# A change to a kernel

A Trainium2 kernel in raw Bass. Each change is traced through the code before it is run; then its result is given, and at the end why.

## The inputs

From the reference program:

~~~python
D_MODEL = 1024
BATCH = 1
SEQ = 1024
DEPTH = 1
DEC_BATCH = 8
DEC_SEQ = 8
PAST_LEN = 4096
PAGE_SIZE = 128
N_HEADS = 8
HEAD_DIM = 64
N_KV_HEADS = 2
GROUP = N_HEADS // N_KV_HEADS
ATTN_DIM = N_HEADS * HEAD_DIM
KV_DIM = N_KV_HEADS * HEAD_DIM
N_IDX_HEADS = 4
IDX_DIM = 64
TOPK_MAX = 256
CONV_DIM = D_MODEL - ATTN_DIM
CONV_WIDTH = 3
MIX_DIM = ATTN_DIM + CONV_DIM
D_FF = 2816
PLE_DIM = 256
ROPE_THETA = 10000.0
RMS_EPS = 1e-6
Q_BLOCK = 128
_SPLITS = (ATTN_DIM, KV_DIM, KV_DIM, N_IDX_HEADS * IDX_DIM, IDX_DIM, N_IDX_HEADS, CONV_DIM, CONV_DIM, CONV_DIM)
PROJ_DIM = ATTN_DIM + 2 * KV_DIM + N_IDX_HEADS * IDX_DIM + IDX_DIM + N_IDX_HEADS + 3 * CONV_DIM
kernel_name = 'hybrid_dsa_shortconv_macaron_step'
_drawn_inputs = setup_inputs
def setup_inputs(seed: int = 0) -> dict:
    key = jax.random.key(seed)
    ks = jax.random.split(key, 32)
    f32 = jnp.float32
    n_pages = PAST_LEN // PAGE_SIZE
    n_pool = (DEC_BATCH * n_pages * 5) // 4
    def nrm(k, shape, scale):
        return jax.random.normal(k, shape, f32) * scale
    def gain(k, shape):
        return 1.0 + 0.05 * jax.random.normal(k, shape, f32)
    page_table = jax.random.permutation(ks[0], n_pool)[:DEC_BATCH * n_pages].reshape(DEC_BATCH, n_pages).astype(jnp.int32)
    return {
        'x_prompt': nrm(ks[1], (BATCH, SEQ, D_MODEL), 1.0),
        'x_sample': nrm(ks[2], (DEC_BATCH, DEC_SEQ, D_MODEL), 1.0),
        'cache_k': nrm(ks[3], (DEPTH, n_pool, PAGE_SIZE, N_KV_HEADS, HEAD_DIM), 1.0),
        'cache_v': nrm(ks[4], (DEPTH, n_pool, PAGE_SIZE, N_KV_HEADS, HEAD_DIM), 1.0),
        'cache_idx_k': nrm(ks[5], (DEPTH, n_pool, PAGE_SIZE, IDX_DIM), 1.0),
        'state_conv': nrm(ks[6], (DEPTH, DEC_BATCH, CONV_WIDTH - 1, CONV_DIM), 1.0),
        'page_table': page_table,
        'p_prompt': nrm(ks[7], (DEPTH, BATCH, SEQ, PLE_DIM), 1.0),
        'p_sample': nrm(ks[8], (DEPTH, DEC_BATCH, DEC_SEQ, PLE_DIM), 1.0),
        'g_ffn1': gain(ks[9], (DEPTH, D_MODEL)),
        'w1_gate': nrm(ks[10], (DEPTH, D_MODEL, D_FF), D_MODEL ** -0.5),
        'w1_up': nrm(ks[11], (DEPTH, D_MODEL, D_FF), D_MODEL ** -0.5),
        'w1_down': nrm(ks[12], (DEPTH, D_FF, D_MODEL), D_FF ** -0.5),
        'g_mix': gain(ks[13], (DEPTH, D_MODEL)),
        'w_in': nrm(ks[14], (DEPTH, D_MODEL, PROJ_DIM), D_MODEL ** -0.5),
        'conv_w': nrm(ks[15], (DEPTH, CONV_WIDTH, CONV_DIM), CONV_WIDTH ** -0.5),
        'w_out': nrm(ks[16], (DEPTH, MIX_DIM, D_MODEL), MIX_DIM ** -0.5),
        'g_ffn2': gain(ks[17], (DEPTH, D_MODEL)),
        'w2_gate': nrm(ks[18], (DEPTH, D_MODEL, D_FF), D_MODEL ** -0.5),
        'w2_up': nrm(ks[19], (DEPTH, D_MODEL, D_FF), D_MODEL ** -0.5),
        'w2_down': nrm(ks[20], (DEPTH, D_FF, D_MODEL), D_FF ** -0.5),
        'g_ple': gain(ks[21], (DEPTH, D_MODEL)),
        'w_ple_gate': nrm(ks[22], (DEPTH, D_MODEL, D_MODEL), D_MODEL ** -0.5),
        'w_ple_proj': nrm(ks[23], (DEPTH, PLE_DIM, D_MODEL), PLE_DIM ** -0.5),
        'g_final': gain(ks[24], (D_MODEL,)),
    }
def setup_inputs(seed=0):
    import zlib
    import numpy as np
    out = dict(_drawn_inputs(seed))
    spreads = {}
    factors = {'g_ffn2': 3.735, 'g_ple': 7.362}
    for name, (base, spread) in spreads.items():
        noise = np.random.default_rng([zlib.crc32(name.encode()), seed]).standard_normal(out[name].shape)
        drawn = base * np.exp(spread * noise) if base else spread * noise
        out[name] = __import__('jax').numpy.asarray(drawn.astype(out[name].dtype))
    for name, factor in factors.items():
        out[name] = (out[name] * factor).astype(out[name].dtype)
    return out
~~~

## The kernel

This version passes the check below. Parts that the changes do not touch are left out, as marked.

~~~python
import numpy as np
import concourse.bass as bass
from concourse import mybir
from contextlib import ExitStack
f32, f32r, bf16, i32 = mybir.dt.float32, mybir.dt.float32r, mybir.dt.bfloat16, mybir.dt.int32
ALU, ACT, AX = mybir.AluOpType, mybir.ActivationFunctionType, mybir.AxisListType
D, FF = 1024, 2816
SEQ, NB, DT = 1024, 8, 8
T = SEQ + NB * DT
KT, FT = D // 128, FF // 128
PAIRS = FT // 2
PAST, PAGE = 4096, 128
PAGES = PAST // PAGE
NPOOL = NB * PAGES * 5 // 4
TOPK = 256
HALF = PAST // 2
HW = HALF + DT
NS = PAST + DT
CH = [(0, 364), (364, 362), (726, 362)]
N_IN, N_OUT, N_PLE = 21, 8, 8
T_K, T_Q, T_V, T_CONV = 3, 4, 8, 9
NEG = -3.0e38
STRUCK = -3.3e38
OFF = -float(2 ** 100)
W_READY = 16 + 1
DVE_LO = {4: 1, 7: 4}
POOL_LO = [kt for kt in range(KT) if kt not in DVE_LO.values()]
# ... lines 28 to 56 left out
def first_norm():
    for c in range(3):
        for m in range(KT):
            yield "down", c, m
        yield "sums", c, 0
        yield "spread", c, 0
        for kt in range(KT):
            yield "scale", c, kt
def program(nc, x_in, consts_in, ident_in, sel_in, wg_in, ptab_in, rope_in, w_gu, w_d, w_ring, w_pp,
            idx_pages, kv_pages, p_in, y_out, k_out, v_out, ik_out, conv_out, x_spill, idx_flat):
    ctx = ExitStack()
    with ctx:
        def at(name, shape, dt, offset):
            return nc.alloc_sbuf_tensor_at(name, shape, dt, offset=16512 + offset)
        def sem(name):
            return ctx.enter_context(nc.semaphore(name))
        ones = at("ones", [128, 128], f32, 0)
        consts = at("consts", [128, 64], f32, 512)
        eps = at("eps", [128, 1], f32, 768)
        zero = at("zero", [128, 1], f32, 800)
        ident = at("ident", [128, 2, 128], f32, 832)
        tri = ident[:, 1, :]
        sel = at("sel", [128, NB, 64], bf16, 1856)
        conv_st = at("conv_st", [128, 4, NB, 2], f32, 2880)
        iw = at("iw", [128, 9, 4], f32, 3136)
        conv_new = at("conv_new", [128, 4, 18], f32, 3296)
        ptab = at("ptab", [1, NB * PAGES], i32, 3584)
        m8 = at("m8", [128, 8], f32, 4608)
        mx = at("mx", [128, 2], f32, 4640)
        nb = at("nb", [128, 2], f32, 4672)
        rs = at("rs", [128, 2], f32, 4704)
        ri = at("ri", [128, 2], f32, 4736)
        mx9 = at("mx9", [64, 2, 9], f32, 4768)
        tau = at("tau", [128, 1], f32, 4864)
        cnt = at("cnt", [128, 8], f32, 4896)
        cstmp = at("cstmp", [128, 2, NB, 2], f32, 4928)
        wgt = at("wgt", [128, 2, 128], f32, 5056)
        x = at("x", [128, KT, T], f32, 6144)
        convf = at("convf", [128, 4, T], f32, 6144)
        tb = [at(f"tb{i}", [128, T], f32, 23552 + 4352 * i) for i in range(4)]
        attn = at("attn", [128, 4, T], f32, 23552)
        xn_hi = at("xn_hi", [128, KT, T], f32r, 40960)
        xn_lo = at("xn_lo", [128, KT, T], f32r, 75776)
        h_hi = at("h_hi", [128, 2, T], f32r, 135168)
        h_lo = at("h_lo", [128, 2, T], f32r, 143872)
        gu_hi = [at(f"gu_hi{s}", [128, 2, KT, 128], f32r, o) for s, o in enumerate((168960, 110592))]
# ... lines 103 to 111 left out
        sq_last = [at(f"sq_last{kt}", [128, T], f32, 152576 + 4352 * kt) for kt in range(KT)]
        sq = [sq_low, sq_high, sq_low, sq_high, sq_last]
        diag = at("diag", [128, 3, 128], f32, 206848)
        ssq = at("ssq", [128, T], f32, 208384)
        rstd = at("rstd", [128, 2, 2, 3], f32, 6080)
        wi_hi = [at(f"wi_hi{s}", [128, KT, 128], f32r, 110592 + 4096 * s) for s in range(2)]
        wi_lo = [at(f"wi_lo{s}", [128, KT, 128], f32r, 118784 + 4096 * s) for s in range(2)]
        wraw = [at(f"wraw{s}", [128, KT, 128], f32, 126976 + 4096 * s) for s in range(2)]
        rope = at("rope", [128, 2, T], f32, 135168)
        qT = at("qT", [128, 4, T], f32, 143872)
        kT = at("kT", [128, T], f32, 161280)
        iqT = at("iqT", [128, 2, T], f32, 165632)
        ikT = at("ikT", [128, T], f32, 174336)
        iwT = at("iwT", [128, T], f32, 187136)
        V = at("V", [128, 8, 128], f32, 178688)
        vT = at("vT", [128, T], f32, 182784)
        scores = at("scores", [128, 4608], f32, 187136)
        rl = at("rl", [128, 2, 512], f32, 205568)
        iqbd = at("iqbd", [128, 4, 64], f32, 209664)
        ikn = at("ikn", [128, 4, DT], f32, 210688)
        Wm = at("Wm", [128, 2, 64], f32, 210816)
        WT = at("WT", [128, 2, 128], f32, 211328)
        kn = at("kn", [128, NB * DT], f32, 212352)
        idxp = [at(f"idxp{s}", [128, 4, 512], f32, 40960 + 8192 * s) for s in range(2)]
        R = [at(f"R{s}", [128, 2, 512], f32, 57344 + 4096 * s) for s in range(2)]
        S0 = at("S0", [128, HW], f32, 65536)
        Wk = at("Wk", [128, HW], f32, 73760)
        eqb = at("eqb", [128, HW], bf16, 81984)
        cum = at("cum", [128, HW], f32, 86112)
        vals = at("vals", [128, TOPK], f32, 94336)
        valsB = at("valsB", [64, TOPK], f32, 95360)
        smask = at("smask", [128, HW], bf16, 96384)
        qbd = at("qbd", [128, NB, 64], f32, 100512)
        vn = at("vn", [DT, NB, 128], f32, 102560)
        Sx = [at("Sx0", [128, 1024], f32, 205568), at("Sx1", [128, 1024], f32, 40960)]
        PT = [at("PT0", [128, 8, 128], f32, 45056), at("PT1", [128, 8, 128], f32, 49152)]
        Sa = [at(f"Sa{s}", [64, NS], f32, 40960 + 16416 * s) for s in range(2)]
# ... lines 149 to 157 left out
        ps = ctx.enter_context(nc.psum_tensor("ps", [128, 8, 512], f32))
        gain = lambda k, kt: consts[:, k * KT + kt:k * KT + kt + 1]
        tap = lambda j, w: consts[:, 40 + 3 * j + w:41 + 3 * j + w]
        causal8 = consts[64:128, 52:60]
        def block_cols(b):
            o = 128 * (b * (b + 1) // 2)
            return scores[:, o:o + 128 * (b + 1)]
        x_loaded = [sem(f"x_loaded{c}") for c in range(3)]
        consts_loaded, sel_loaded, sel_ready, memset_done = sem("consts_loaded"), sem("sel_loaded"), sem("sel_ready"), sem("memset_done")
        sq_done, ssq_done, sums_done, rms_done, recip_done = sem("sq_done"), sem("ssq_done"), sem("sums_done"), sem("rms_done"), sem("recip_done")
        diag_done, spread_done, xnf_done, xn_hi_done = sem("diag_done"), sem("spread_done"), sem("xnf_done"), sem("xn_hi_done")
        xn_pool, xn_dve = sem("xn_pool"), sem("xn_dve")
        F = []
        for f in range(2):
            F.append({n: sem(f"ffn{f}_{n}") for n in (
                "gu_loaded", "d_loaded", "gu_hi_done", "gu_ready", "d_hi_done", "d_ready", "gate_done", "up_done",
                "silu_done", "hmul_done", "h_hi_done", "h_ready", "down_done", "acc_done")})
        idx_gathered, x_spilled, rope_loaded = sem("idx_gathered"), sem("x_spilled"), sem("rope_loaded")
        wi_loaded = [sem(f"wi_loaded{s}") for s in range(2)]
        wi_hi_done, wi_ready, z_done, z_free = sem("wi_hi_done"), sem("wi_ready"), sem("z_done"), sem("z_free")
        iw_out, iw_done, iw_copied = sem("iw_out"), sem("iw_done"), sem("iw_copied")
        rope_step, rope_dve = sem("rope_step"), sem("rope_dve")
        rope_pstep, rope_pool, conv_step, conv_done = sem("rope_pstep"), sem("rope_pool"), sem("conv_step"), sem("conv_done")
        idx_mm, idx_relu, idx_acc = sem("idx_mm"), sem("idx_relu"), sem("idx_acc")
        prep_zero, prep_dve, wt_done, wm_t, wm_ready = sem("prep_zero"), sem("prep_dve"), sem("wt_done"), sem("wm_t"), sem("wm_ready")
        kn_ready, qbd_zero, qbd_ready, s0_pad = sem("kn_ready"), sem("qbd_zero"), sem("qbd_ready"), sem("s0_pad")
        v_t, v_copied = sem("v_t"), sem("v_copied")
        idx_loaded = [sem(f"idx_loaded{s}") for s in range(2)]
        si_mm, si_relu, si_w, si_evac = sem("si_mm"), sem("si_relu"), sem("si_w"), sem("si_evac")
        top_step = sem("top_step")
        qk_done, smax_done, nb_done, exp_done, ri_done, norm_done = sem("qk_done"), sem("smax_done"), sem("nb_done"), sem("exp_done"), sem("ri_done"), sem("norm_done")
        tr_done, pt_done, pv_done, o_done, mask_ready = sem("tr_done"), sem("pt_done"), sem("pv_done"), sem("o_done"), sem("mask_ready")
        stop_step, smask_ready = sem("stop_step"), sem("smask_ready")
        kv_loaded = [sem(f"kv_loaded{s}") for s in range(3)]
        s_mm, s_evac, s_mx, s_nb, s_exp, s_ri, s_norm = sem("s_mm"), sem("s_evac"), sem("s_mx"), sem("s_nb"), sem("s_exp"), sem("s_ri"), sem("s_norm")
        s_tr, s_pt, s_pv, s_o = sem("s_tr"), sem("s_pt"), sem("s_pv"), sem("s_o")
        x_back, mix_hi, mixa_ready, mixc_ready, wo_added = [sem(f"x_back{j}") for j in range(4)], sem("mix_hi"), sem("mixa_ready"), sem("mixc_ready"), sem("wo_added")
        pe_loaded, pe_hi_done, pe_ready = sem("pe_loaded"), sem("pe_hi_done"), sem("pe_ready")
        pp_loaded = [sem(f"pp_loaded{s}") for s in range(2)]
        pp_hi_done, pp_ready = sem("pp_hi_done"), sem("pp_ready")
        pg_done, pj_done, sig_done, pmul_done, ple_done = sem("pg_done"), sem("pj_done"), sem("sig_done"), sem("pmul_done"), sem("ple_done")
        stored = sem("stored")
        y_stored = sem("y_stored")
        def wait(eng, s, v):
            if v > 0:
                eng.wait_ge(s, v)
        def x_final(eng, k, c, m):
            if k == 0:
                eng.wait_ge(x_loaded[c], 16)
            elif k in (1, 3):
                eng.wait_ge(F[k // 2]["acc_done"], 2 + 24 * (PAIRS - 1) + 8 * c + m + 1)
            elif k == 2:
                eng.wait_ge(wo_added, 3 * m + c + 1)
            else:
                eng.wait_ge(ple_done, 3 * m + c + 1)
        def steps_to(k, c, m, tiles):
            return 3 * tiles * k + (3 * m + c + 1 if k in (2, 4) else tiles * c + m + 1)
        def add_square(eng, k, c, m):
            if m == 0:
                return
            o, n = CH[c]
            done = steps_to(k, c, m - 1, KT - 1)
            eng.wait_ge(sq_done, steps_to(k, c, m, KT))
            wait(eng, ssq_done, done - 1)
            eng.tensor_tensor(ssq[:, o:o + n], (sq[k][0] if m == 1 else ssq)[:, o:o + n], sq[k][m][:, o:o + n], ALU.add).then_inc(ssq_done, 1)
        def normed(eng, k, c):
            eng.wait_ge(xn_pool, len(POOL_LO) * (3 * k + c + 1))
            eng.wait_ge(xn_dve, len(DVE_LO) * (3 * k + c + 1))
# ... lines 226 to 233 left out
            def page_numbers(first):
                return nc.values_load_multi_w_load_instructions(ptab[0:1, bass.ds(first, 8)], engines=(mybir.EngineType.SP,),
                                                                min_val=0, max_val=NPOOL - 1)[1]
            def gather(i, j):
                for r, page in enumerate(page_numbers(i * PAGES + j)):
                    sp.dma_start(idx_flat[bass.ds(i, 1), :, bass.ds(j * PAGE + r * PAGE, PAGE)],
                                 idx_pages[bass.ds(page, 1)]).then_inc(idx_gathered, 16)
            def ffn_loads(f, i, beside):
                with sp.Fori(0, 2) as s:
                    sp.wait_ge(F[f]["gu_ready"], i * 2 + s + 1)
                    sp.dma_start(raw_gu[:, :, :, :], w_gu[f][bass.ds(i * 2 + s, 1)].rearrange("o p a k n -> p (o a) k n")).then_inc(F[f]["gu_loaded"], 16)
                    if beside:
                        gather(i, s * 8)
                with sp.Fori(0, 2) as s:
                    sp.wait_ge(F[f]["d_ready"], i * 2 + s + 1)
                    sp.dma_start(raw_d[:, :], w_d[f][bass.ds(i * 2 + s, 1)].rearrange("o p n -> p (o n)")).then_inc(F[f]["d_loaded"], 16)
                    if beside:
                        gather(i, s * 8 + 16)
# ... lines 252 to 256 left out
            def ring_load(w):
                wait(sp, wi_ready, w - 1)
                sp.dma_start(wraw[w % 2][:, :, :], w_ring[w]).then_inc(wi_loaded[w % 2], 16)
# ... lines 260 to 277 left out
            def idx_load(kc):
                wait(sp, si_mm, 2 * (kc - 1))
                sp.dma_start(idxp[kc % 2][:, :, :],
                             idx_flat[:, :, kc * 512:kc * 512 + 512].rearrange("(pr b) d k -> (b d) pr k", b=2)).then_inc(idx_loaded[kc % 2], 16)
            for kc in range(8):
                idx_load(kc)
            def kv_load(b):
                with sp.Fori(0, PAGES // 8) as j:
                    for r, page in enumerate(page_numbers(j * 8 + b * PAGES)):
                        sp.dma_start(kv[b % 3][:, bass.ds(j * 8 + r, 1), :], kv_pages[bass.ds(page, 1)].rearrange("o p n -> p o n")).then_inc(kv_loaded[b % 3], 16)
# ... lines 288 to 327 left out
        def _(pool):
# ... lines 329 to 331 left out
            def norm(k, order):
                for what, c, m in order:
                    o, n = CH[c]
                    if what == "down" and k and m in (2, 4, 6):
                        add_square(nc.gpsimd, k, c, m)
                    elif what == "scale" and m in POOL_LO and k < 4:
                        pool.wait_ge(xn_hi_done, KT * (3 * k + c) + m + 1)
                        nc.gpsimd.tensor_tensor(xn_lo[:, m, o:o + n], sq[k][m][:, o:o + n], xn_hi[:, m, o:o + n].bitcast(f32), ALU.subtract).then_inc(xn_pool, 1)
            def ffn(f):
                s_ = F[f]
                pool.drain().then_inc(s_["gu_ready"], 1)
                pool.drain().then_inc(s_["d_ready"], 1)
                def split_gu(i, s):
                    pool.wait_ge(s_["gu_loaded"], i * 32 + 16 * (s + 1))
                    pool.wait_ge(s_["up_done"], i * 6 + (3 * s + 1))
                    nc.gpsimd.tensor_tensor(gu_hi[s][:, :, :, :], raw_gu[:, :, :, :], zero[:, :].unsqueeze(2).unsqueeze(3).to_broadcast([128, 2, KT, 128]), ALU.add).then_inc(s_["gu_hi_done"], 1)
                    pool.wait_ge(s_["gu_hi_done"], i * 2 + (s + 1))
                    nc.gpsimd.tensor_tensor(gu_lo[s][:, :, :, :], raw_gu[:, :, :, :], gu_hi[s][:, :, :, :].bitcast(f32), ALU.subtract).then_inc(s_["gu_ready"], 1)
                def split_d(i):
                    pool.wait_ge(s_["down_done"], i * 24 + W_READY)
                    for s in range(2):
                        pool.wait_ge(s_["d_loaded"], i * 32 + 16 * (s + 1))
                        nc.gpsimd.tensor_tensor(d_hi[:, s, :], raw_d[:, :], zero[:, :].to_broadcast([128, D]), ALU.add).then_inc(s_["d_hi_done"], 1)
                        pool.wait_ge(s_["d_hi_done"], i * 2 + (s + 1))
                        nc.gpsimd.tensor_tensor(d_lo[:, s, :], raw_d[:, :], d_hi[:, s, :].bitcast(f32), ALU.subtract).then_inc(s_["d_ready"], 1)
# ... lines 357 to 367 left out
            def ring_lo(w):
                pool.wait_ge(wi_hi_done, w + 1)
                nc.gpsimd.tensor_tensor(wi_lo[w % 2][:, :, :], wraw[w % 2][:, :, :], wi_hi[w % 2][:, :, :].bitcast(f32), ALU.subtract).then_inc(wi_ready, 1)
# ... lines 371 to 376 left out
            def step(ins, s, count):
                count[0] += 1
                ins.then_inc(s, 1)
                pool.wait_ge(s, count[0])
            rsteps, csteps = [0], [0]
            g = nc.gpsimd
            for t in range(T_K, N_IN):
                if t in range(T_K, T_V):
# ... lines 385 to 390 left out
                    step(g.tensor_tensor(zs[:, :], zs[:, :], rope[:, 1, :], ALU.mult), rope_pstep, rsteps)
                    g.tensor_tensor(dst, z[:, :], zs[:, :], ALU.add).then_inc(rope_pool, 1)
                    if t == T_K:
                        pool.wait_ge(rope_pool, 1)
                        g.tensor_copy(kn[:, :], kT[:, SEQ:T]).then_inc(kn_ready, 1)
                if t >= T_CONV and (t - T_CONV) % 3 == 2:
# ... lines 397 to 407 left out
                    for lag in (1, 2):
# ... lines 409 to 411 left out
                        st(g.tensor_tensor(us(yb)[:, :, 0:lag], us(yb)[:, :, 0:lag], cstmp[:, lag - 1, :, 2 - lag:2], ALU.add))
                    g.tensor_tensor(convf[:, j, :], yb[:, :], cb[:, :], ALU.mult).then_inc(conv_done, 1)
                if t + 2 < N_IN:
                    ring_lo(t + 2)
# ... lines 416 to 426 left out
            for u in range(64):
                n = 128 * (u // 8 + 1)
                pool.wait_ge(ri_done, u + 1)
                g.tensor_scalar(Sx[u % 2][:, 0:n], Sx[u % 2][:, 0:n], ri[:, u % 2:u % 2 + 1], None, ALU.mult).then_inc(norm_done, 1)
            ring_lo(N_IN)
            for c, (o, n) in enumerate(CH):
# ... lines 433 to 448 left out
        def _(act):
            A = nc.scalar.activation
# ... lines 451 to 453 left out
            def square(k, c, m):
                o, n = CH[c]
                x_final(act, k, c, m)
                A(sq[k][m][:, o:o + n], x[:, m, o:o + n], ACT.Square).then_inc(sq_done, 1)
            def norm(k, order, step_square):
                for what, c, m in order:
                    o, n = CH[c]
                    if what == step_square:
                        square(k, c, KT - 1 if k in (2, 4) else m)
                    elif what == "sums":
                        act.wait_ge(sums_done, 3 * k + c + 1)
                        A(rstd[:, c % 2, 0, :], ps[:, c, 0:3], ACT.Sqrt, bias=eps[:, :], scale=1.0 / D).then_inc(rms_done, 1)
                    elif what == "scale" and k < 4:
                        act.wait_ge(xnf_done, KT * (3 * k + c) + m + 1)
                        A(xn_hi[:, m, o:o + n], sq[k][m][:, o:o + n], ACT.Copy).then_inc(xn_hi_done, 1)
# ... lines 469 to 481 left out
            def ring_hi(w):
                act.wait_ge(wi_loaded[w % 2], 16 * (w // 2 + 1))
                if w in (0, N_IN + N_OUT):
                    act.wait_ge(F[w // N_IN]["up_done"], 4 + 6 * PAIRS)
                elif w < N_IN + N_OUT:
                    wait(act, z_done, 3 * (w - 1))
                else:
                    wait(act, pg_done, 3 * (w - 1 - N_IN - N_OUT))
                A(wi_hi[w % 2][:, :, :], wraw[w % 2][:, :, :], ACT.Copy).then_inc(wi_hi_done, 1)
# ... lines 491 to 534 left out
                evac(t)
                ring_hi(t + 2)
            q = 0
            normed(act, 1, 2)
            for b in range(2, 8):
                for h in range(4):
                    for o in range(0, 128 * (b + 1), 512):
                        n = min(512, 128 * (b + 1) - o)
                        act.wait_ge(idx_mm, q + 1)
                        wait(act, idx_acc, q - 1)
                        A(rl[:, q % 2, 0:n], ps[:, 6 + q % 2, 0:n], ACT.Relu).then_inc(idx_relu, 1)
                        q += 1
            for t in range(3, N_IN):
                evac(t)
                if t + 2 < N_IN:
                    ring_hi(t + 2)
            for i in range(2):
                act.wait_ge(v_t, i + 1)
                A(V[:, 4 * i:4 * i + 4, :].rearrange("p a b -> p (a b)"), ps[:, 6 + i, :], ACT.Copy).then_inc(v_copied, 1)
            for i in range(2):
                act.wait_ge(v_t, 3 + i)
                A(vn[:, 4 * i:4 * i + 4, :].rearrange("p a b -> p (a b)"), ps[0:DT, 6 + i, :], ACT.Copy).then_inc(v_copied, 1)
            for kc in range(9):
                n = 512 if kc < 8 else DT
                for gr in range(2):
                    act.wait_ge(si_mm, 2 * kc + gr + 1)
                    if gr == 0:
                        wait(act, si_w, kc - 1)
                    A(R[kc % 2][:, gr, 0:n], ps[:, 2 * (kc % 2) + gr, 0:n], ACT.Relu).then_inc(si_relu, 1)
                act.wait_ge(si_w, kc + 1)
                half, o = (kc // 4, (kc % 4) * 512) if kc < 8 else (1, HALF)
                A(S0[64 * half:64 * half + 64, o:o + n], ps[64 * half:64 * half + 64, 4 + kc % 2, 0:n], ACT.Copy).then_inc(si_evac, 1)
            G = 0
            def pt_evac(u, G):
                nblk = u // 8 + 1
                for o in range(0, nblk, 4):
                    k = min(4, nblk - o)
                    act.wait_ge(tr_done, G + 1)
                    if o == 0:
                        wait(act, pv_done, u - 1)
                    A(PT[u % 2][:, o:o + k, :].rearrange("p a b -> p (a b)"), ps[:, 4 + G % 2, 0:128 * k], ACT.Copy).then_inc(pt_done, 1)
                    G += 1
                return G
            for u in range(65):
                if u < 64:
                    n = 128 * (u // 8 + 1)
                    act.wait_ge(nb_done, u + 1)
                    A(Sx[u % 2][:, 0:n], Sx[u % 2][:, 0:n], ACT.Exp, bias=nb[:, u % 2:u % 2 + 1], scale=0.125,
                      accum_out=rs[:, u % 2:u % 2 + 1]).then_inc(exp_done, 1)
                if u >= 1:
                    G = pt_evac(u - 1, G)
            for b in range(NB + 1):
                if b < NB:
                    act.wait_ge(s_nb, b + 1)
                    A(Sa[b % 2][:, :], Sa[b % 2][:, :], ACT.Exp, bias=nb[0:64, b % 2:b % 2 + 1], scale=0.125,
                      accum_out=rs[0:64, b % 2:b % 2 + 1]).then_inc(s_exp, 1)
                if b >= 1:
                    a = b - 1
# ... lines 593 to 624 left out
            def ple_hi(m):
                if m:
                    ring_hi(N_IN + N_OUT + m)
                act.wait_ge(pp_loaded[m % 2], 16 * (m // 2 + 1))
                wait(act, pj_done, 3 * (m - 1))
                A(pp_hi[m % 2][:, :, :], pp_raw[m % 2][:, :, :], ACT.Copy).then_inc(pp_hi_done, 1)
# ... lines 631 to 633 left out
            def sigmoid(m, c):
                o, n = CH[c]
                act.wait_ge(pg_done, 3 * m + c + 1)
                wait(act, pmul_done, 3 * (m - 1) + c + 1)
                A(silu[:, c, 0:n], ps[:, c, 0:n], ACT.Sigmoid).then_inc(sig_done, 1)
# ... lines 639 to 650 left out
        def _(dve):
            v = nc.vector
            dve.wait_ge(consts_loaded, 16 * 5)
            def norm(k, order, add):
                for what, c, m in order:
                    o, n = CH[c]
# ... lines 657 to 674 left out
                    elif what == "scale":
                        dve.wait_ge(spread_done, 3 * k + c + 1)
                        out = sq[k][m][:, o:o + n] if k < 4 else y[:, m, o:o + n]
                        v.scalar_tensor_tensor(out=out, in0=x[:, m, o:o + n], scalar=gain(k, m),
                                               in1=ps[:, 3 + c, 0:n], op0=ALU.mult, op1=ALU.mult).then_inc(xnf_done, 1)
                        if k < 4 and m in DVE_LO:
                            kt = DVE_LO[m]
                            dve.wait_ge(xn_hi_done, KT * (3 * k + c) + kt + 1)
                            v.tensor_tensor(xn_lo[:, kt, o:o + n], sq[k][kt][:, o:o + n], xn_hi[:, kt, o:o + n].bitcast(f32), ALU.subtract).then_inc(xn_dve, 1)
            def ffn(f):
                s_ = F[f]
                dve.drain().then_inc(s_["hmul_done"], 3)
                dve.drain().then_inc(s_["acc_done"], 2)
                def h_parts(i):
                    for s in range(2):
                        for c, (o, n) in enumerate(CH):
                            u = i * 6 + (3 * s + c)
                            dve.wait_ge(s_["silu_done"], u + 1)
                            dve.wait_ge(s_["up_done"], u + 5)
                            v.tensor_tensor(hf[:, c, 0:n], silu[:, c, 0:n], ps[:, 3 + c, 0:n], ALU.mult).then_inc(s_["hmul_done"], 1)
                            dve.wait_ge(s_["h_hi_done"], u + 1)
                            v.tensor_tensor(h_lo[:, s, o:o + n], hf[:, c, 0:n], h_hi[:, s, o:o + n].bitcast(f32), ALU.subtract).then_inc(s_["h_ready"], 1)
                def add(i, c, m):
                    o, n = CH[c]
                    dve.wait_ge(s_["down_done"], i * 24 + (W_READY + 8 * c + m + 1))
                    v.scalar_tensor_tensor(out=x[:, m, o:o + n], in0=ps[:, 6 + m % 2, 0:n], scalar=0.5,
                                           in1=x[:, m, o:o + n], op0=ALU.mult, op1=ALU.add).then_inc(s_["acc_done"], 1)
                with dve.Fori(0, PAIRS - 1) as i:
                    h_parts(i)
# ... lines 704 to 709 left out
            def step(ins, s):
                count[id(s)] = count.get(id(s), 0) + 1
                ins.then_inc(s, 1)
                dve.wait_ge(s, count[id(s)])
# ... lines 714 to 718 left out
            for t in range(3):
# ... lines 720 to 723 left out
                step(v.tensor_tensor(zs[:, :], zs[:, :], rope[:, 1, :], ALU.mult), rope_step)
                v.tensor_tensor(dst, z[:, :], zs[:, :], ALU.add).then_inc(rope_dve, 1)
            dve.wait_ge(iw_done, 1)
            v.tensor_copy(iw[:, :, :], ps[:, 6, 0:288].rearrange("p (a b) -> p a b", b=32)[:, :, 0:4]).then_inc(iw_copied, 1)
# ... lines 728 to 738 left out
            for gr in range(2):
                for h in range(4):
                    pick = lambda a: a[:, gr, :].rearrange("p (b h t) -> p b h t", h=4, t=DT)[:, :, h, :]
                    last = v.tensor_scalar(pick(WT), pick(wgt), iw[:, 8, h:h + 1], None, ALU.mult)
            last.then_inc(wt_done, 1)
            q = 0
            for b in range(2, 8):
                sc = block_cols(b)
                for h in range(4):
                    for o in range(0, 128 * (b + 1), 512):
# ... lines 749 to 751 left out
                        if h == 0:
                            v.tensor_scalar(sc[:, o:o + n], rl[:, q % 2, 0:n], iw[:, b, 0:1], None, ALU.mult).then_inc(idx_acc, 1)
                        else:
                            v.scalar_tensor_tensor(out=sc[:, o:o + n], in0=rl[:, q % 2, 0:n], scalar=iw[:, b, h:h + 1],
                                                   in1=sc[:, o:o + n], op0=ALU.mult, op1=ALU.add).then_inc(idx_acc, 1)
                        q += 1
                dve.wait_ge(idx_acc, q)
                last = v.tensor_tensor(sc[:, 128 * b:], sc[:, 128 * b:], tri, ALU.add)
            last.then_inc(top_step, 1)
            count[id(top_step)] = 1
            dve.wait_ge(wm_t, 1)
            for gr in range(2):
                last = v.tensor_copy(Wm[:, gr, :], ps[:, 6, 128 * gr + 64:128 * gr + 128])
            last.then_inc(wm_ready, 1)
            dve.wait_ge(top_step, 1)
            m0, m1 = block_cols(0), block_cols(1)
            v.tensor_scalar(m0, tri, OFF, None, ALU.max)
            v.memset(m1[:, 0:128], 0.0)
            v.tensor_scalar(m1[:, 128:256], tri, OFF, None, ALU.max)
            for b in range(2, 8):
                sc = block_cols(b)
                with dve.Fori(0, TOPK // 32) as i:
                    for r in range(4):
                        v.max(m8[:, :], sc)
                        dve.drain()
                        v.match_replace(sc, m8[:, :], sc, STRUCK)
                        dve.drain()
                v.tensor_scalar(sc, sc, -3.2e38, OFF, ALU.is_ge, ALU.mult)
            dve.drain()
            dve.wait_ge(si_evac, 9)
            dve.wait_ge(s0_pad, 1)
            step(v.tensor_tensor(S0[64:128, HALF:HW], S0[64:128, HALF:HW], causal8, ALU.add), stop_step)
            def o_evac(k):
                dve.wait_ge(pv_done, 2 * k + 2)
                b, g_ = divmod(k, 4)
                v.tensor_copy(attn[:, g_, 128 * b:128 * b + 128], ps[:, 6 + k % 2, 0:128]).then_inc(o_done, 1)
            groups = [0]
            for u in range(64):
                groups.append(groups[-1] + (u // 8 + 1 + 3) // 4)
            dve.wait_ge(conv_done, 4)
            for u in range(64):
                n = 128 * (u // 8 + 1)
                s = u % 2
                dve.wait_ge(qk_done, u + 1)
                if u >= 2:
                    dve.wait_ge(tr_done, groups[u - 1])
                v.tensor_tensor_reduce(out=Sx[s][:, 0:n], in0=ps[:, 2 * s:2 * s + 2, :].rearrange("p a b -> p (a b)")[:, 0:n],
                                       in1=block_cols(u // 8), scale=1.0, scalar=NEG, op0=ALU.add, op1=ALU.max,
                                       accum_out=mx[:, s:s + 1]).then_inc(smax_done, 1)
                dve.wait_ge(smax_done, u + 1)
                v.tensor_scalar(nb[:, s:s + 1], mx[:, s:s + 1], -0.125, None, ALU.mult).then_inc(nb_done, 1)
                cur = S0 if u < 2 else Wk
                r = u // 2
                if u % 2 == 0:
                    step(v.max(vals[:, 8 * r:8 * r + 8], cur[:, :]), stop_step)
                else:
                    step(v.match_replace(Wk[:, :], vals[:, 8 * r:8 * r + 8], cur[:, :], STRUCK), stop_step)
                dve.wait_ge(exp_done, u + 1)
                v.reciprocal(ri[:, s:s + 1], rs[:, s:s + 1]).then_inc(ri_done, 1)
# ... lines 811 to 813 left out
            st(v.tensor_copy(valsB[:, :], vals[64:128, ::-1]))
            st(v.tensor_tensor(valsB[:, :], valsB[:, :], vals[0:64, :], ALU.max))
            st(v.tensor_reduce(tau[0:64, :], valsB[:, :], axis=AX.X, op=ALU.min))
            st(v.tensor_copy(tau[64:128, :], tau[0:64, :]))
            st(v.tensor_scalar(Wk[:, :], S0[:, :], tau[:, :], None, ALU.is_gt, ALU.add, accum_out=cnt[:, 0:1]))
            st(v.tensor_scalar(eqb[:, :], S0[:, :], tau[:, :], None, ALU.is_equal, ALU.add, accum_out=cnt[:, 1:2]))
            v.tensor_copy(cnt[0:64, 2:3], cnt[64:128, 0:1])
            v.tensor_copy(cnt[64:128, 2:3], cnt[0:64, 0:1])
            v.memset(cnt[0:64, 3:4], 0.0)
            st(v.tensor_copy(cnt[64:128, 3:4], cnt[0:64, 1:2]))
            st(v.tensor_tensor(cnt[:, 4:5], cnt[:, 0:1], cnt[:, 2:3], ALU.add))
            st(v.tensor_tensor(cnt[:, 4:5], cnt[:, 4:5], cnt[:, 3:4], ALU.add))
            st(v.tensor_scalar(cnt[:, 5:6], cnt[:, 4:5], -1.0, float(TOPK), ALU.mult, ALU.add))
            st(v.tensor_tensor_scan(cum[:, :], eqb[:, :], eqb[:, :], 0.0, ALU.add, ALU.max))
            st(v.scalar_tensor_tensor(out=cum[:, :], in0=cum[:, :], scalar=cnt[:, 5:6], in1=eqb[:, :], op0=ALU.is_le, op1=ALU.mult))
            st(v.tensor_tensor(Wk[:, :], Wk[:, :], cum[:, :], ALU.add))
            v.tensor_scalar(smask[:, :], Wk[:, :], -1.0, -OFF, ALU.add, ALU.mult).then_inc(smask_ready, 1)
            o_evac(31)
            def s_out(b):
                dve.wait_ge(s_pv, b + 1)
                for n in range(2):
                    last = v.tensor_copy(attn[64 * n:64 * n + 64, :, SEQ + 8 * b:SEQ + 8 * b + 8],
                                         ps[64 * n:64 * n + 64, 6 + b % 2, 32 * n:32 * n + 32].rearrange("p (g t) -> p g t", t=DT))
                last.then_inc(s_o, 1)
            dve.wait_ge(smask_ready, 1)
            for b in range(NB):
                s = b % 2
                for kc in range(9):
# ... lines 842 to 846 left out
                    v.tensor_scalar(Sa[s][:, 512 * kc:512 * kc + n], ps[0:64, q % 4, 0:n], 1.0, None, ALU.mult, ALU.max,
                                    accum_out=mx9[:, s, kc:kc + 1]).then_inc(s_evac, 1)
                dve.wait_ge(s_evac, 9 * (b + 1))
                v.tensor_reduce(mx[0:64, s:s + 1], mx9[:, s, :], axis=AX.X, op=ALU.max).then_inc(s_mx, 1)
                dve.wait_ge(s_mx, b + 1)
                v.tensor_scalar(nb[0:64, s:s + 1], mx[0:64, s:s + 1], -0.125, None, ALU.mult).then_inc(s_nb, 1)
                dve.wait_ge(s_exp, b + 1)
                v.reciprocal(ri[0:64, s:s + 1], rs[0:64, s:s + 1]).then_inc(s_ri, 1)
                dve.wait_ge(s_ri, b + 1)
                v.tensor_scalar(Sa[s][:, :], Sa[s][:, :], ri[0:64, s:s + 1], None, ALU.mult).then_inc(s_norm, 1)
                if b >= 1:
                    s_out(b - 1)
# ... lines 859 to 862 left out
            def residual(m, c):
                o, n = CH[c]
                w = N_IN + m
                dve.wait_ge(x_back[m // 2], 16)
                dve.wait_ge(z_done, 3 * w + c + 1)
                v.tensor_tensor(x[:, m, o:o + n], ps[:, (3 * w + c) % 6, 0:n], x[:, m, o:o + n], ALU.add).then_inc(wo_added, 1)
            for m in range(N_OUT - 1):
                for c in range(3):
# ... lines 871 to 877 left out
            def embed(m, c):
                o, n = CH[c]
                q = 3 * m + c
                dve.wait_ge(sig_done, q + 1)
                dve.wait_ge(pj_done, q + 1)
                v.tensor_tensor(hf[:, c, 0:n], silu[:, c, 0:n], ps[:, 3 + c, 0:n], ALU.mult).then_inc(pmul_done, 1)
                dve.wait_ge(pmul_done, q + 1)
                v.tensor_tensor(x[:, m, o:o + n], x[:, m, o:o + n], hf[:, c, 0:n], ALU.add).then_inc(ple_done, 1)
            for m in range(N_PLE - 1):
                for c in range(3):
# ... lines 888 to 894 left out
        def _(pe):
            mm = nc.tensor.matmul
            def split_mm(out, hi, lo, mhi, mlo, first, last):
                mm(out, hi, mhi, start=first, stop=False)
                mm(out, hi, mlo, start=False, stop=False)
                return mm(out, lo, mhi, start=False, stop=last)
# ... lines 901 to 932 left out
                def down(i, c, m):
                    o, n = CH[c]
                    if m == 0:
                        pe.wait_ge(s_["h_ready"], i * 6 + (3 + c + 1))
                    pe.wait_ge(s_["acc_done"], i * 24 + (8 * c + m + 1))
                    for s in range(2):
                        last = split_mm(ps[:, 6 + m % 2, 0:n], d_hi[:, s, 128 * m:128 * m + 128], d_lo[:, s, 128 * m:128 * m + 128],
                                        h_hi[:, s, o:o + n], h_lo[:, s, o:o + n], s == 0, s == 1)
                    last.then_inc(s_["down_done"], 1)
# ... lines 942 to 948 left out
            def ring_tile(par, bank0, ready, free):
                ready()
                for c, (o, n) in enumerate(CH):
                    free(c)
                    for kt in range(KT):
                        last = split_mm(ps[:, (bank0 + c) % 6, 0:n], wi_hi[par][:, kt, :], wi_lo[par][:, kt, :],
                                        xn_hi[:, kt, o:o + n], xn_lo[:, kt, o:o + n], kt == 0, kt == KT - 1)
                    last.then_inc(z_done, 1)
            pe.wait_ge(memset_done, 1)
            def ffn_free(f):
                pe.drain().then_inc(F[f]["down_done"], W_READY)
                pe.drain().then_inc(F[f]["up_done"], 4)
            ffn_free(0)
            norm(0, first_norm(), None)
            ffn(0)
            for t in range(3):
                def free(c, t=t):
                    if t == 0:
                        normed(pe, 1, c)
                    wait(pe, z_free, 3 * t + c - 5)
# ... lines 969 to 1012 left out
            def si_logits(kc):
                n = 512 if kc < 8 else DT
                if kc < 8:
                    pe.wait_ge(idx_loaded[kc % 2], 16 * (kc // 2 + 1))
                for gr in range(2):
                    wait(pe, si_relu, 2 * (kc - 2) + gr + 1)
                    for pr in range(2):
                        rhs = idxp[kc % 2][:, 2 * gr + pr, :] if kc < 8 else ikn[:, 2 * gr + pr, :]
                        last = mm(ps[64 * pr:64 * pr + 64, 2 * (kc % 2) + gr, 0:n], iqbd[:, 2 * gr + pr, :], rhs, start=True, stop=True)
                    last.then_inc(si_mm, 1)
# ... lines 1023 to 1036 left out
            def qk(u):
                b, r = divmod(u, 8)
                g_, n_ = divmod(r, 2)
                wait(pe, smax_done, u - 1)
                for a, o in enumerate(range(0, 128 * (b + 1), 512)):
                    n = min(512, 128 * (b + 1) - o)
                    last = mm(ps[:, 2 * (u % 2) + a, 0:n], qT[64 * n_:64 * n_ + 64, g_, 128 * b:128 * b + 128],
                              kT[64 * n_:64 * n_ + 64, o:o + n], start=True, stop=True)
                last.then_inc(qk_done, 1)
            G = 0
# ... lines 1047 to 1069 left out
            def s_qk(b):
                pe.wait_ge(kv_loaded[b % 3], 16 * PAGES * (b // 3 + 1))
                for kc in range(9):
                    q = 9 * b + kc
                    n = 512 if kc < 8 else DT
                    half, o = (kc // 4, (kc % 4) * 512) if kc < 8 else (1, HALF)
                    wait(pe, s_evac, q - 3)
                    out = ps[0:64, q % 4, 0:n]
                    rhs = kv[b % 3][:, 4 * kc:4 * kc + 4, 0:128] if kc < 8 else kn[:, DT * b:DT * b + DT]
                    mm(out, qbd[:, b, :], rhs, start=True, stop=False)
                    mm(out, sel[64 * half:64 * half + 64, b, :], smask[64 * half:64 * half + 64, o:o + n], start=False, stop=True).then_inc(s_mm, 1)
# ... lines 1081 to 1103 left out
            def free(c, m):
                if m == 0:
                    pe.wait_ge(mixa_ready, c + 1)
                    pe.wait_ge(mixc_ready, c + 1)
                wait(pe, wo_added, 3 * m + c - 5)
# ... lines 1109 to 1111 left out
            def tile_part(bank, par, what, c):
                o, n = CH[c]
                for kt in range(0, KT // 2) if what == "head" else range(KT // 2, KT):
                    last = split_mm(ps[:, bank, 0:n], wi_hi[par][:, kt, :], wi_lo[par][:, kt, :],
                                    xn_hi[:, kt, o:o + n], xn_lo[:, kt, o:o + n], kt == 0, kt == KT - 1)
                return last
            w_last = N_IN + N_OUT - 1
            pe.wait_ge(wi_ready, w_last + 1)
            def wo_part(what, c, m):
                if what == "head":
                    free(c, N_OUT - 1)
                last = tile_part((3 * w_last + c) % 6, w_last % 2, what, c)
                if what == "rest":
                    last.then_inc(z_done, 1)
            norm(2, tile_tail(), wo_part)
            ffn(1)
            def proj(m, c):
                o, n = CH[c]
                for kt in range(2):
                    last = split_mm(ps[:, 3 + c, 0:n], pp_hi[m % 2][:, kt, :], pp_lo[m % 2][:, kt, :],
                                    pe_hi[:, kt, o:o + n], pe_lo[:, kt, o:o + n], kt == 0, kt == 1)
                last.then_inc(pj_done, 1)
            def gate(m, what, c):
                w = N_IN + N_OUT + m
                if what == "head":
                    if m == 0:
                        normed(pe, 3, c)
                    wait(pe, pmul_done, 3 * (m - 1) + c + 1)
                last = tile_part(c, w % 2, what, c)
                if what == "rest":
                    last.then_inc(pg_done, 1)
# ... lines 1143 to 1153 left out
            def last_part(what, c, m):
                gate(N_PLE - 1, what, c)
                if what == "rest":
                    proj(N_PLE - 1, c)
            norm(4, tile_tail(), last_part)
def kernel(**inputs):
# ... lines 1160 to 1163 left out
    def tokens(prompt, sample, width):
        both = np.concatenate([prompt.reshape(-1, width), sample.reshape(-1, width)])
        return np.ascontiguousarray(both.reshape(T, width // 128, 128).transpose(2, 1, 0))
    def tiles(w):
        return w.reshape(w.shape[0] // 128, 128, -1, 128).transpose(2, 1, 0, 3)
# ... lines 1169 to 1194 left out
    pos = np.concatenate([np.arange(SEQ), np.tile(PAST + np.arange(DT), NB)]).astype(np.float32)
# ... lines 1196 to 1213 left out
    t = {k: nc.dram_tensor("in_" + k, a.shape, mybir.dt.from_np(a.dtype), kind="ExternalInput").ap() for k, a in arrays.items()}
    outs = {"y": (128, KT, T), "k": (128, T), "v": (128, T), "ik": (64, T), "conv": (128, 4, 18)}
    o = {k: nc.dram_tensor("out_" + k, s, f32, kind="ExternalOutput").ap() for k, s in outs.items()}
    x_spill = nc.dram_tensor("x_spill", (128, KT, T), f32, kind="Internal").ap()
    idx_flat = nc.dram_tensor("idx_flat", (NB, 64, PAST), f32, kind="Internal").ap()
# ... lines 1219 to 1231 left out
~~~

## The check

Each version is built for the chip and then run in the instruction-level simulator with its race detector on. The run must end, and the outputs must be finite and agree with the reference within bounds. A version can fail by a data race, a semaphore race, a deadlock, NaN or inf, wrong values, a read of memory that it has not written, or a refusal by the build. The simulator fills memory that was never written with NaN and refuses most reads of bytes that still belong to an earlier tile.

## Change 1, to the kernel above

~~~diff
--- before.py
+++ after.py
@@ -81,7 +81,6 @@
         iw = at("iw", [128, 9, 4], f32, 3136)
         conv_new = at("conv_new", [128, 4, 18], f32, 3296)
         ptab = at("ptab", [1, NB * PAGES], i32, 3584)
-        m8 = at("m8", [128, 8], f32, 4608)
         mx = at("mx", [128, 2], f32, 4640)
         nb = at("nb", [128, 2], f32, 4672)
         rs = at("rs", [128, 2], f32, 4704)
@@ -127,6 +126,17 @@
         vT = at("vT", [128, T], f32, 182784)
         scores = at("scores", [128, 4608], f32, 187136)
         rl = at("rl", [128, 2, 512], f32, 205568)
+        hit = [at(f"hit{b}", [128, 128 * (b + 1)], bf16, o)
+               for b, o in ((2, 5056), (3, 205568), (4, 206592), (5, 207872), (6, 178688), (7, 180480))]
+        equal = at("equal", [128, 1024], bf16, 205568)
+        reached = at("reached", [128, 6], f32, 4608)
+        bit_f = at("bit_f", [128, 6], f32, 4640)
+        room = at("room", [128, 6], f32, 4672)
+        keep = at("keep", [128, 6], i32, 4704)
+        thr = at("thr", [128, 6], i32, 4736)
+        cand = at("cand", [128, 6], i32, 4768)
+        bit_i = at("bit_i", [128, 6], i32, 4896)
+        ties = at("ties", [128, 1024], mybir.dt.float16, 207616)
         iqbd = at("iqbd", [128, 4, 64], f32, 209664)
         ikn = at("ikn", [128, 4, DT], f32, 210688)
         Wm = at("Wm", [128, 2, 64], f32, 210816)
@@ -184,7 +194,7 @@
         v_t, v_copied = sem("v_t"), sem("v_copied")
         idx_loaded = [sem(f"idx_loaded{s}") for s in range(2)]
         si_mm, si_relu, si_w, si_evac = sem("si_mm"), sem("si_relu"), sem("si_w"), sem("si_evac")
-        top_step = sem("top_step")
+        top_step, hits_done = sem("top_step"), sem("hits_done")
         qk_done, smax_done, nb_done, exp_done, ri_done, norm_done = sem("qk_done"), sem("smax_done"), sem("nb_done"), sem("exp_done"), sem("ri_done"), sem("norm_done")
         tr_done, pt_done, pv_done, o_done, mask_ready = sem("tr_done"), sem("pt_done"), sem("pv_done"), sem("o_done"), sem("mask_ready")
         stop_step, smask_ready = sem("stop_step"), sem("smask_ready")
@@ -550,6 +560,7 @@
                     ring_hi(t + 2)
             for i in range(2):
                 act.wait_ge(v_t, i + 1)
+                act.wait_ge(hits_done, 1)
                 A(V[:, 4 * i:4 * i + 4, :].rearrange("p a b -> p (a b)"), ps[:, 6 + i, :], ACT.Copy).then_inc(v_copied, 1)
             for i in range(2):
                 act.wait_ge(v_t, 3 + i)
@@ -768,15 +779,52 @@
             v.tensor_scalar(m0, tri, OFF, None, ALU.max)
             v.memset(m1[:, 0:128], 0.0)
             v.tensor_scalar(m1[:, 128:256], tri, OFF, None, ALU.max)
+            def reach(cand_f, op, out):
+                for b in range(2, 8):
+                    last = v.tensor_scalar(hit[b - 2][:, :], block_cols(b), cand_f[:, b - 2:b - 1], None, op, ALU.add,
+                                           accum_out=out[:, b - 2:b - 1])
+                return last
+            v.memset(bit_f[:, :], float(2 ** 31))
+            v.memset(cand[:, :].bitcast(f32), 0.0)
+            dve.drain()
+            reach(cand[:, :].bitcast(f32), ALU.is_ge, reached)
+            dve.drain()
+            v.tensor_scalar(thr[:, :], reached[:, :], TOPK - 0.5, -1.0, ALU.is_lt, ALU.mult)
+            v.tensor_scalar(bit_f[:, :], bit_f[:, :], 0.5, None, ALU.mult)
+            dve.drain()
+            v.tensor_copy(bit_i[:, :], bit_f[:, :])
+            dve.drain()
+            v.tensor_tensor(cand[:, :], thr[:, :], bit_i[:, :], ALU.bitwise_xor)
+            dve.drain()
+            with dve.Fori(0, 31) as i:
+                reach(cand[:, :].bitcast(f32), ALU.is_ge, reached)
+                dve.drain()
+                v.scalar_tensor_tensor(out=keep[:, :], in0=reached[:, :], scalar=TOPK - 0.5, in1=bit_f[:, :], op0=ALU.is_ge, op1=ALU.mult)
+                dve.drain()
+                v.tensor_scalar(bit_f[:, :], bit_f[:, :], 0.5, None, ALU.mult)
+                v.tensor_tensor(thr[:, :], thr[:, :], keep[:, :], ALU.bitwise_xor)
+                dve.drain()
+                v.tensor_copy(bit_i[:, :], bit_f[:, :])
+                dve.drain()
+                v.tensor_tensor(cand[:, :], thr[:, :], bit_i[:, :], ALU.bitwise_xor)
+                dve.drain()
+            t_f = thr[:, :].bitcast(f32)
+            last = reach(t_f, ALU.is_gt, reached)
+            last.then_inc(hits_done, 1)
+            dve.drain()
+            v.tensor_scalar(room[:, :], reached[:, :], -1.0, float(TOPK), ALU.mult, ALU.add)
+            dve.drain()
             for b in range(2, 8):
-                sc = block_cols(b)
-                with dve.Fori(0, TOPK // 32) as i:
-                    for r in range(4):
-                        v.max(m8[:, :], sc)
-                        dve.drain()
-                        v.match_replace(sc, m8[:, :], sc, STRUCK)
-                        dve.drain()
-                v.tensor_scalar(sc, sc, -3.2e38, OFF, ALU.is_ge, ALU.mult)
+                sc, n, t = block_cols(b), 128 * (b + 1), t_f[:, b - 2:b - 1]
+                v.tensor_scalar(equal[:, 0:n], sc, t, None, ALU.is_equal)
+                dve.drain()
+                v.tensor_tensor_scan(ties[:, 0:n], equal[:, 0:n], equal[:, 0:n], 0.0, ALU.add, ALU.max)
+                dve.drain()
+                v.scalar_tensor_tensor(out=ties[:, 0:n], in0=ties[:, 0:n], scalar=room[:, b - 2:b - 1], in1=equal[:, 0:n], op0=ALU.is_gt, op1=ALU.mult)
+                dve.drain()
+                v.scalar_tensor_tensor(out=sc, in0=sc, scalar=t, in1=ties[:, 0:n], op0=ALU.is_lt, op1=ALU.add)
+                dve.drain()
+                v.tensor_scalar(sc, sc, OFF, None, ALU.mult)
             dve.drain()
             dve.wait_ge(si_evac, 9)
             dve.wait_ge(s0_pad, 1)
~~~

### Trace

1. The diff, hunk by hunk.
 - Hunk 1 removes `m8` (byte 4608).
 - Hunk 2 adds `hit` (bf16 masks at 5056, 205568, 206592, 207872, 178688, 180480), `equal` 205568, `ties` (float16) 207616, and six-column tables `reached` 4608, `bit_f` 4640, `room` 4672, `keep` 4704, `thr` 4736, `cand` 4768, `bit_i` 4896.
 - Hunk 3 adds semaphore `hits_done`.
 - Hunk 4 makes ScalarE wait `hits_done` 1 before each `V` copy.
 - Hunk 5 replaces the max/match_replace selection for blocks 2..7 with a bitwise threshold search, a tie scan and a mask.

2. Does removing `m8` leave a reader? Its printed uses are the removed `v.max` and `match_replace`; top-8 for the samples uses `vals`. None is left in the printed lines.

3. Small tables: each is 6×4 = 24 bytes. `reached` ends at 4632, `bit_f` 4664, `room` 4696, `keep` 4728, `thr` 4760, `cand` 4792, `bit_i` 4920; `cstmp` begins at 4928. They lie over `mx`, `nb`, `rs`, `ri`, `mx9` and `cnt`. The first other-engine touch of those is ScalarE's Exp at `act.wait_ge(nb_done, u + 1)`, and `nb_done` comes from VectorE after the whole selection. GpSimd reads `ri` after `ri_done`, later still. The aliases are closed.

4. Large tables.
 - Block 2: 384×2 = 768 bytes, 5056..5824, inside `wgt` (5056..6080). The printed reader of `wgt` is VectorE's own WT building, earlier on the same queue.
 - Blocks 3, 4, 5: 1024, 1280 and 1536 bytes, ending at 206592, 207872 and 209408, inside `rl` (205568..209664). ScalarE's last `rl` write raised `idx_relu`; VectorE's `dve.wait_ge(idx_acc, q)` follows its own last read.
 - Blocks 6, 7: 1792 and 2048 bytes, 178688..182528, inside `V` (178688..182784), clear of `ikT` below and `vT` above.
 - `equal` ends at 207616 where `ties` starts; `ties` ends at 209664, where `iqbd` begins.

5. Can ScalarE's `V` copy meet a `hit` write? The copy for i = 0 covers 178688..180736, so it touches blocks 6 and 7. `last = reach(t_f, ALU.is_gt, reached)` returns the b = 7 instruction, and `last.then_inc(hits_done, 1)` fires on its completion. Block 6 precedes it on VectorE, which the Trainium skill describes as a strict FIFO whose next operation starts only after the pipe empties, with engine-attached increments firing on completion. Nothing writes `hit` afterwards; `equal` and `ties` lie elsewhere. The wait closes it.

6. Can the new wait deadlock? From the `idx_relu` loop on, VectorE before the increment waits for `idx_relu` (ScalarE work placed earlier), `idx_acc`, `wm_t` and `top_step`; the search itself has only drains. The `wm_t` producer on TensorE is left out. A cycle would need it placed behind `v_copied`; nothing printed says so, and Wm is prepared for the sample indexer. ScalarE's evacuations come before the `V` loop, and the printed VectorE search waits for none of the later copies. No cycle is shown.

7. Semaphore race: `hits_done` has one increment, 0 to 1, and both trips wait for 1. No clear exists. It is sound.

8. Sign pass. `cand` = 0.0; `reached` counts scores ≥ 0. `thr` = (reached < 255.5)·(−1), so 0 or 0xFFFFFFFF as int32. `bit_f` goes 2^31 → 2^30, and a drain stands before `tensor_copy(bit_i, bit_f)`, then another before the xor. The candidate is 0x40000000 (2.0) or 0xBFFFFFFF (just above −2). The Trainium skill says bitwise operations pass raw bits, so int32 values beyond 2^24 survive the xor. Powers of two convert exactly.

9. Loop trips. i = 0: `keep` = (reached ≥ 255.5)·2^30; drain; `bit_f` becomes 2^29 while `thr ^= keep`, which share no operand; drain; `bit_i`; drain; next `cand`; drain. A middle trip i = 15 tests 2^15. The last, i = 30, tests 2^0; the trailing 0.5 conversion feeds only an unused `cand`. Bits 30..0 are all covered by 31 trips.

10. Can a candidate be NaN? In the negative branch, if 0xBFFFFFFF fails, the next is 0xDFFFFFFF, about −3.7e19. Each row in blocks 2..7 has at least 257 causal keys of modest score, so it is kept. The positive branch reaches exponent 255 only for gigantic scores. `thr` = 0xFFFFFFFF is read only as int32 until it has settled. No NaN arises. For negatives, clearing a magnitude bit raises the value, so keeping it when at least 256 reach it finds the 256th largest; the is_gt count is then at most 255.

11. Ties. `room` = 256 − count(> t), at least 1. The scan numbers equal entries 1..at most 1024, exact in float16. (ties > room)·equal marks the surplus, keeping the lowest indices. Then (sc < t) + ties is 0 for chosen and 1 for dropped, times OFF = 0 or −2^100, as the old last line gave. Masked entries near −3e38 fall below t and get OFF. Each dependent pair has a drain; block b's final multiply touches only `sc`, and block b+1 uses its own columns.

12. Operand legality. The accumulator form matches `eqb`'s `tensor_scalar(..., None, is_equal, add, accum_out=...)`: bf16 mask, fp32 accumulator. Pointer scalars are fp32 [128,1]. All operands are SBUF at partition 0, so no quadrants differ. The scan's float16 output is new. The Trainium skill does not say whether a builder check objects; at most 1024 units fit exactly, so values are safe.

13. Are the neighbours kept? The removed block had no semaphore. `dve.drain()`, `si_evac` and `s0_pad` still follow. `m0` and `m1` writes come before many drains, and `top_step` is still awaited ahead of them.

14. Weighing. The riskiest access is `hit` for blocks 6 and 7 over `V`, closed by `act.wait_ge(hits_done, 1)` and its increment on the last reach. Residual doubts are the unprinted position of `wm_t` and the float16 scan. No fault follows from the printed lines; the forecast is a pass.

Verdict before the run: it passes the check (chance of passing: 82 in 100).

### Result

The version passed the check.

## Why change 1 passed

A near version failed with a data race:

~~~text
RaceCondition: Single-core race (core 0)
WRITE(junk_132) without proper synchronization with prior op WRITE(junk_132) which is DVE instruction #595, but this WRITE is only synchronized with DVE instructions through #594.
Prior Instruction I-5469 : DVE TensorScalarPtr out=[dt.bfloat16@junk_132_set:[[1024, 128], [1, 384]], dt.float32@reached_133_set:[[6, 128], [1, 1]]] in=[dt.float32@scores_130_set+384:[[4608, 128], [1, 384]], dt.float32@cand_138_set:[[6, 128], [1, 1]]] op0=AluOpType.is_ge reverse0=False op1=AluOpType.add reverse1=False apply_transpose=False is_tensor_scalar_addr=False is_scalar_tensor_tensor=False is_tensor_tensor_scan=False negate_second_output=False 
[cut]
~~~

From that version to this one (the hunks that bear on the fault; 2 others are left out):

~~~diff
--- before.py
+++ after.py
@@ -193,5 +195,5 @@
         idx_loaded = [sem(f"idx_loaded{s}") for s in range(2)]
         si_mm, si_relu, si_w, si_evac = sem("si_mm"), sem("si_relu"), sem("si_w"), sem("si_evac")
-        top_step = sem("top_step")
+        top_step, hits_done = sem("top_step"), sem("hits_done")
         qk_done, smax_done, nb_done, exp_done, ri_done, norm_done = sem("qk_done"), sem("smax_done"), sem("nb_done"), sem("exp_done"), sem("ri_done"), sem("norm_done")
         tr_done, pt_done, pv_done, o_done, mask_ready = sem("tr_done"), sem("pt_done"), sem("pv_done"), sem("o_done"), sem("mask_ready")
@@ -559,4 +561,5 @@
             for i in range(2):
                 act.wait_ge(v_t, i + 1)
+                act.wait_ge(hits_done, 1)
                 A(V[:, 4 * i:4 * i + 4, :].rearrange("p a b -> p (a b)"), ps[:, 6 + i, :], ACT.Copy).then_inc(v_copied, 1)
             for i in range(2):
@@ -779,6 +782,7 @@
             def reach(cand_f, op, out):
                 for b in range(2, 8):
-                    last = v.tensor_scalar(junk[:, 0:128 * (b + 1)], block_cols(b), cand_f[:, b - 2:b - 1], None, op, ALU.add,
+                    last = v.tensor_scalar(hit[b - 2][:, :], block_cols(b), cand_f[:, b - 2:b - 1], None, op, ALU.add,
                                            accum_out=out[:, b - 2:b - 1])
+                return last
             v.memset(bit_f[:, :], float(2 ** 31))
             v.memset(cand[:, :].bitcast(f32), 0.0)
@@ -806,5 +810,6 @@
                 dve.drain()
             t_f = thr[:, :].bitcast(f32)
-            reach(t_f, ALU.is_gt, reached)
+            last = reach(t_f, ALU.is_gt, reached)
+            last.then_inc(hits_done, 1)
             dve.drain()
             v.tensor_scalar(room[:, :], reached[:, :], -1.0, float(TOPK), ALU.mult, ALU.add)
~~~

Most easily broken was `reach`: six `v.tensor_scalar` instructions in a row with no drain among them, each writing a full mask besides its accumulator.

In the near version all six masks went to `junk`, starting at column 0. The message reports two writes of `junk_132`; the prior is the b = 2 instruction (384 columns, `reached` column 0), #595, while the later write is synchronized only through #594. The later one is likely the b = 3 write. The rule comes from the message: program order on VectorE does not count as synchronization between two writes of the same bytes.

Here `hit[b - 2][:, :]` gives each block its own bytes: 5056..5824, 205568..206592, 206592..207872, 207872..209408, 178688..180480, 180480..182528, none overlapping. Accumulator columns differ too. Repeated calls are separated by `dve.drain()`, and so is the later reuse by `equal` and `ties`.

Blocks 6 and 7 lie over `V`, so ScalarE's copy needs the added `act.wait_ge(hits_done, 1)`. Dropping that wait is not run. The skill pages warn that the pipe flush is no data-visibility fence; whether the shared mask, which `reach` never reads back, would harm a chip is not run.

The trace in hindsight. Steps 4 and 5 carry the forecast: step 4's byte ranges are right, and those of the six `hit` masks are disjoint, but no step asks about six undrained mask writes in `reach`, the near version's fault.

Step 5 is false in "Nothing writes `hit` afterwards; `equal` and `ties` lie elsewhere": `equal` (205568..207616) covers block 3 and most of block 4, `ties` (207616..209664) the rest of 4 and all of 5. The drain after `hits_done` orders them; only the masks of blocks 2, 6 and 7 stay untouched by them. Its "next operation starts only after the pipe empties" is also too strong: the skill page says an instruction that is not held starts earlier.

Step 6 rested on the left-out `wm_t` producer and step 12 on an unknown builder check; the pass settles both for build and simulator.

To carry over. When back-to-back VectorE instructions each emit a discarded full-size output beside an accumulator, check that those outputs occupy disjoint bytes or have a drain, or a wait that covers the earlier write, between them, then check who else owns the bytes borrowed for them.
